# A change to a kernel

A Trainium2 kernel in Tile. Each change is traced through the code before it is run; then its result is given, and at the end why.

## The inputs

From the reference program:

~~~python
D_MODEL = 1024
BATCH = 1
SEQ = 1024
DEPTH = 1
HEAD_DIM = 64
NA_HEADS = 8
NA_WIDTH = NA_HEADS * HEAD_DIM
NA_KR_MAX = 8
NA_KC = 16
GRID_W = 64
WG_HEADS = 8
WG_KV_HEADS = 2
WG_WIDTH = WG_HEADS * HEAD_DIM
WG_KV_WIDTH = WG_KV_HEADS * HEAD_DIM
WINDOW = 128
WG_BLOCK = 128
N_EXPERTS = 16
EC_CAPACITY_FACTOR = 2
D_FF = 2048
IN_SPLITS = (NA_WIDTH, NA_WIDTH, NA_WIDTH, WG_WIDTH, WG_KV_WIDTH, WG_KV_WIDTH, D_MODEL, D_MODEL)
IN_WIDTH = sum(IN_SPLITS)
LN_EPS = 1e-5
DN_ALPHA = (2 * DEPTH) ** 0.25
DN_BETA = (8 * DEPTH) ** -0.25
NEG_INF = -1e30
kernel_name = "hybrid_natten_wgqa_ecmoe_deepnorm"
_drawn_inputs = setup_inputs
def setup_inputs(seed: int = 0) -> dict:
    key = jax.random.key(seed)
    ks = jax.random.split(key, 17)
    f = jnp.float32
    nrm = lambda k, shape, s: jax.random.normal(k, shape, f) * s
    L = DEPTH
    return {
        "x": nrm(ks[0], (BATCH, SEQ, D_MODEL), 1.0),
        "w_in": nrm(ks[1], (L, D_MODEL, IN_WIDTH), D_MODEL ** -0.5),
        "b_in": nrm(ks[2], (L, IN_WIDTH), 0.01),
        "rpb": nrm(ks[3], (L, NA_HEADS, 2 * NA_KR_MAX - 1, 2 * NA_KC - 1), 0.02),
        "sink": nrm(ks[4], (L, WG_HEADS), 0.5),
        "w_branch_a": nrm(ks[5], (L, NA_WIDTH, D_MODEL), DN_BETA * NA_WIDTH ** -0.5),
        "w_branch_b": nrm(ks[6], (L, WG_WIDTH, D_MODEL), DN_BETA * WG_WIDTH ** -0.5),
        "w_out": nrm(ks[7], (L, D_MODEL, D_MODEL), DN_BETA * D_MODEL ** -0.5),
        "ln1_g": 1.0 + nrm(ks[8], (L, D_MODEL), 0.02),
        "ln1_b": nrm(ks[9], (L, D_MODEL), 0.01),
        "w_router": nrm(ks[10], (L, D_MODEL, N_EXPERTS), D_MODEL ** -0.5),
        "w_gate": nrm(ks[11], (L, N_EXPERTS, D_MODEL, D_FF), D_MODEL ** -0.5),
        "w_up": nrm(ks[12], (L, N_EXPERTS, D_MODEL, D_FF), D_MODEL ** -0.5),
        "w_down": nrm(ks[13], (L, N_EXPERTS, D_FF, D_MODEL), DN_BETA * D_FF ** -0.5),
        "ln2_g": 1.0 + nrm(ks[14], (L, D_MODEL), 0.02),
        "ln2_b": nrm(ks[15], (L, D_MODEL), 0.01),
    }
def setup_inputs(seed=0):
    import zlib
    import numpy as np
    out = dict(_drawn_inputs(seed))
    spreads = {}
    factors = {'b_in': 8.0,
     'rpb': 43.795,
     'sink': 8.0,
     'ln1_g': 2.751,
     'ln1_b': 5.488,
     'ln2_g': 8.262,
     'ln2_b': 16.474}
    for name, (base, spread) in spreads.items():
        noise = np.random.default_rng([zlib.crc32(name.encode()), seed]).standard_normal(out[name].shape)
        drawn = base * np.exp(spread * noise) if base else spread * noise
        out[name] = __import__('jax').numpy.asarray(drawn.astype(out[name].dtype))
    for name, factor in factors.items():
        out[name] = (out[name] * factor).astype(out[name].dtype)
    return out
~~~

## The kernel

This version passes the check below. Parts that the changes do not touch are left out, as marked.

~~~python
from contextlib import ExitStack
import concourse.bass as bass
import concourse.tile as tile
from concourse import mybir
from concourse._compat import with_exitstack
from concourse.masks import make_identity
F32 = mybir.dt.float32
F32R = mybir.dt.float32r
I32 = mybir.dt.int32
U32 = mybir.dt.uint32
AF = mybir.ActivationFunctionType
ALU = mybir.AluOpType
PSUM = bass.MemoryType.PSUM
DRAM = bass.MemoryType.DRAM
P = 128
S = 1024
D = 1024
KD = D // P
HD = 64
GRID = 64
E = 16
CAP = 128
DFF = 2048
ALPHA = 2.0 ** 0.25
EPS = 1e-5
# ... lines 26 to 31 stand in the diff
N1 = 5
TX = (0, 1, 2, 4, 5)
UJ = 3
EXTRA = {7: (("hh", 1), ("yt", 1)), 9: (("hsh", 1), ("hsl", 1)), 10: (("xsh", 2), ("xsl", 2))}
WAIT = (7, 9, 10)
NA = 5
ZB = 2
SEQ = [0, 0, 0, 0, 0, 1, 0, 1, 1]
for t in range(2, 8):
    SEQ += [t, t - 1, t, t - 1, t, t - 1]
# ... lines 42 to 47 left out
def encoder_block(ctx, tc, x, w_in, b_in, rpb, sink, w_branch_a, w_branch_b, w_out, ln1_g, ln1_b,
                  w_router, w_gate, w_up, w_down, ln2_g, ln2_b, out):
    nc = tc.nc
    x2 = x.rearrange("b s d -> (b s) d")
    out2 = out.rearrange("b s d -> (b s) d")
    win = w_in.rearrange("l d e -> (l d) e")
    wa2 = w_branch_a.rearrange("l d e -> (l d) e")
    wb2 = w_branch_b.rearrange("l d e -> (l d) e")
    wo2 = w_out.rearrange("l d e -> (l d) e")
    wr2 = w_router.rearrange("l d e -> (l d) e")
    drm = ctx.enter_context(tc.tile_pool(name="drm", bufs=1, space=DRAM))
# ... lines 59 to 65 stand in the diff
    stat = ctx.enter_context(tc.tile_pool(name="stat", bufs=4))
    def f32(ap):
        return ap.bitcast(F32)
    ident = cst.tile([P, P], F32, name="ident")
    make_identity(nc, ident)
    p1 = ctx.enter_context(ExitStack())
    wp = p1.enter_context(tc.tile_pool(name="wp", bufs=2, side="right"))
    def wchunk(src, shape):
        raw = wp.tile(shape, F32, name="wraw", tag="wraw", bufs=3)
        nc.sync.dma_start(raw, src)
        hi = wp.tile(shape, F32R, name="whi", tag="whi")
        nc.scalar.activation(hi, raw, AF.Copy)
        lo = wp.tile(shape, F32R, name="wlo", tag="wlo")
        nc.vector.tensor_tensor(lo, raw, f32(hi), op=ALU.subtract)
        return hi, lo
    def w_in_raw(c):
        raw = wp.tile([P, KD, P], F32, name="wraw", tag="wraw", bufs=3)
        nc.sync.dma_start(raw, win[:, c * P:(c + 1) * P].rearrange("(k p) e -> p k e", p=P))
        return raw
    def w_in_split(raw):
        hi = wp.tile([P, KD, P], F32R, name="whi", tag="whi")
        nc.scalar.activation(hi, raw, AF.Copy)
        lo = wp.tile([P, KD, P], F32R, name="wlo", tag="wlo")
        nc.vector.tensor_tensor(lo, raw, f32(hi), op=ALU.subtract)
        return hi, lo
    att = p1.enter_context(ExitStack())
    pp = att.enter_context(tc.tile_pool(name="pp", bufs=2, space=PSUM))
    acp = att.enter_context(tc.tile_pool(name="acp", bufs=1))
# ... lines 94 to 102 stand in the diff
    ctx.enter_context(tc.manual_schedule(engines={mybir.EngineType.PE}))
    xT = {}
    for h in range(2):
        for part in ("hi", "lo"):
            xT[part, h] = xp.tile([P, KD, 512], F32R, name="xT" + part + str(h))
    def x_load(t):
        xt = qkv.tile([P, D], F32, name="xt", tag="k", bufs=6)
        nc.sync.dma_start(xt, x2[t * P:(t + 1) * P, :])
        return xt
    def x_tile(xt, t):
        for h in range(2):
            pt = ptp.tile([P, 4, P], F32, name="pt")
            for j in range(4):
                nc.tensor.transpose(pt[:, j, :], xt[:, (4 * h + j) * P:(4 * h + j + 1) * P], ident)
            sl = slice((t % 4) * P, (t % 4 + 1) * P)
            dst = xT["hi", t // 4][:, 4 * h:4 * h + 4, sl]
            nc.scalar.activation(dst, pt, AF.Copy)
            nc.vector.tensor_tensor(xT["lo", t // 4][:, 4 * h:4 * h + 4, sl], pt, f32(dst), op=ALU.subtract)
    held = {}
    wq, raws = [], []
    def load_raw(n):
        while len(raws) < n and wq:
            c = wq.pop(0)
            raws.append((c, w_in_raw(c)))
    def fetch():
        load_raw(1)
        if raws:
            c, raw = raws.pop(0)
# ... lines 131 to 137 stand in the diff
    load_raw(1)
    xts += [x_load(t) for t in range(4, 6)]
    with tc.manual_schedule(engines={mybir.EngineType.Activation, mybir.EngineType.DVE}):
        for t in range(4):
            x_tile(xts[t], t)
        fetch()
    xts += [x_load(t) for t in range(6, 8)]
    fetch()
    bps = ptp.tile([P, 4, P], F32, name="pt")
    nc.tensor.transpose(bps[:, 0, :34], brow, ident[:34, :34])
    bcol = acp.tile([P, 34], F32, name="bcol")
    nc.vector.tensor_copy(bcol, bps[:, 0, :34])
    def proj(c, nh):
        hi, lo = held["w", c]
        ps = pp.tile([P, 512], F32, name="pj")
        n = 0
        for a, part in ((hi, "hi"), (hi, "lo"), (lo, "hi")):
            for k in range(KD):
                nc.tensor.matmul(ps, a[:, k, :], xT[part, nh][:, k, :], start=(n == 0), stop=(n == 3 * KD - 1))
# ... lines 157 to 189 stand in the diff
            held[key] = ([qkv.tile([P, S], F32R, name="khh", tag="k", bufs=6) for _ in range(2)],
                         [qkv.tile([P, S], F32R, name="kll", tag="k", bufs=6) for _ in range(2)])
# ... lines 192 to 198 stand in the diff
            yield
# ... lines 200 to 223 stand in the diff
        gt = evp.tile([P, 512], F32, name="gt", tag="e")
        nc.scalar.activation(gt, ps, AF.Identity, bias=bcol[:, c:c + 1])
        nc.sync.dma_start(g_d[(c - 18) * P:(c - 17) * P, nh * 512:(nh + 1) * 512], gt)
    queue, later, cur, done = [], [], [None], set()
    def fill(n):
        while n:
            if cur[0] is None:
                if not queue:
                    break
                f, a = queue.pop(0)
                if a[-1] == 0:
                    fetch()
                cur[0] = f(*a)
            try:
                next(cur[0])
            except StopIteration:
                cur[0] = None
                continue
            n -= 1
            for it in list(later):
                it[0] -= 1
                if it[0] <= 0:
                    later.remove(it)
                    it[1]()
        if not queue and cur[0] is None:
            while later:
                later.pop(0)[1]()
# ... lines 251 to 257 stand in the diff
        vB = held["vB"]
        kb0, kb1 = max(n - 1, 0), min(n + 1, 7)
        nk = kb1 - kb0 + 1
        off = (kb0 - n + 1) * P
        W = nk * P
        o = {}
        def scores(g0):
            if g0 == 0:
                o["mx"] = stat.tile([P, 4], F32, name="mx")
                o["st"] = stat.tile([P, 4, 4], F32, name="st")
                o["s"] = spp.tile([P, 4, 384], F32, name="sB", tag="s")
            ps = psc.tile([P, 2, 512], F32, name="sc")
            for g in (g0, g0 + 1):
                q = held["qB", kv, g // 2][g % 2, n // 4][:, (n % 4) * P:(n % 4 + 1) * P]
                for i, kk in enumerate((kBh[kv], kBl[kv])):
                    nc.tensor.matmul(ps[:, g - g0, :W], q, kk[:, kb0 * P:(kb1 + 1) * P], start=(i == 0), stop=(i == 1))
            for g in (g0, g0 + 1):
                nc.vector.tensor_tensor_reduce(out=o["s"][:, g, :W], in0=ps[:, g - g0, :W],
                                               in1=wgt[kv][:, g, off:off + W], scale=0.125, scalar=BIG,
                                               op0=ALU.add, op1=ALU.max, accum_out=o["mx"][:, g:g + 1])
        def soft():
            mx, st, sS = o["mx"], o["st"], o["s"]
            sk = sinkb[:, 4 * kv:4 * kv + 4]
            nc.vector.tensor_tensor(mx, mx, sk, op=ALU.max)
            nc.vector.tensor_scalar(st[:, 0], mx, -1.0, None, op0=ALU.mult)
            nc.vector.tensor_tensor(st[:, 1], sk, mx, op=ALU.subtract)
            nc.scalar.activation(st[:, 1], st[:, 1], AF.Exp)
            for g in range(4):
                nc.scalar.activation(sS[:, g, :W], sS[:, g, :W], AF.Exp, bias=st[:, 0, g:g + 1],
                                     accum_out=st[:, 2, g:g + 1])
            nc.vector.tensor_tensor(st[:, 2], st[:, 2], st[:, 1], op=ALU.add)
            nc.vector.reciprocal(st[:, 3], st[:, 2])
            for g in range(4):
                nc.gpsimd.tensor_scalar(sS[:, g, :W], sS[:, g, :W], st[:, 3, g:g + 1], 1.0,
                                        op0=ALU.mult, op1=ALU.mult)
        def turn(b):
            if b == 0:
                o["pT"] = prp.tile([P, 3, 2, 512], F32R, name="pTB", tag="pt")
            if b >= nk:
                return
            pT = o["pT"]
            pt = ptp.tile([P, 4, P], F32, name="pt")
            for g in range(4):
                nc.tensor.transpose(pt[:, g, :], o["s"][:, g, b * P:(b + 1) * P], ident)
            ptf = pt.rearrange("p g q -> p (g q)")
            nc.scalar.activation(pT[:, b, 0, :], ptf, AF.Copy)
            nc.vector.tensor_tensor(pT[:, b, 1, :], ptf, f32(pT[:, b, 0, :]), op=ALU.subtract)
        def out_():
            pT = o["pT"]
            po = pvp.tile([P, 512], F32, name="po")
            for b in range(nk):
                kb = kb0 + b
                for i in range(2):
                    nc.tensor.matmul(po, vB[kb // 4][:, kb % 4, kv, :], pT[:, b, i, :],
                                     start=(b == 0 and i == 0), stop=(b == nk - 1 and i == 1))
            p2 = po.rearrange("p (a r q) -> p a r q", r=2, q=P)
            y = evp.tile([P, 2, P], F32, name="yB", tag="e")
            for half in range(2):
                tmp = evp.tile([P, 2, P], F32, name="ytmp", tag="e")
                u, q = half * HD, (1 - half) * HD
                nc.scalar.activation(tmp[u:u + HD], p2[q:q + HD, :, half, :], AF.Copy)
                nc.vector.tensor_tensor(y[u:u + HD], p2[u:u + HD, :, half, :], tmp[u:u + HD], op=ALU.add)
            nc.scalar.dma_start(
# ... lines 321 to 405 stand in the diff
    for t in range(4, 8):
        fill(6)
        x_tile(xts[t], t)
    fill(24)
    sinkb = acp.tile([P, 8], F32, name="sinkb")
    nc.scalar.dma_start(sinkb, bass.AP(tensor=sink.tensor, offset=sink.offset, ap=[[0, P], [1, 8]]))
    dist = evp.tile([P, 384], F32, name="dist", tag="e")
    nc.gpsimd.iota(dist, pattern=[[1, 384]], base=-P, channel_multiplier=-1,
                   allow_small_or_imprecise_dtypes=True)
    nc.vector.scalar_tensor_tensor(dist, dist, -1.0, dist, op0=ALU.mult, op1=ALU.max)
    far = evp.tile([P, 384], F32, name="far", tag="e")
    nc.vector.tensor_scalar(far, dist, float(P), 8.0 * NEG, op0=ALU.is_gt, op1=ALU.mult)
    wgt = []
    for kv in range(2):
        t = tbp.tile([P, 4, 384], F32, name="wgt", tag="tb")
        for g in range(4):
# ... lines 422 to 449 stand in the diff
    q1 = [(q_unit, (("qB", 1, c), 14 + c, nh)) for nh in range(2) for c in range(2)]
    na0 = qkv_units(0)
    queue += G(6) + q1 + na0[2:] + G(2) + na0[:2] + G(2)
    for i in range(3):
        q = qkv_units(i + 1)
        queue += q[:2] + q[4:] + G(2) + q[2:4] + G(2)
    queue += list(g0)
# ... lines 457 to 470 stand in the diff
                        held["tab", h] = na_table(h)
            if k[0] == "w":
                while any((("qB", k[1], c), k[2] // 4) not in done for c in range(2)):
                    fill(1)
                st = wg_steps(*k[1:])
            else:
                while any(((m, k[1]), nh) not in done for m in "qkv" for nh in range(2)):
                    fill(1)
                st = na_steps(*k[1:])
        seq, heads, turns = [], list(st[0]) if st else [], list(prev[1]) if prev else []
        while heads or turns:
            seq += [heads.pop(0)] if heads else []
# ... lines 483 to 489 stand in the diff
    rt = ctx.enter_context(tc.tile_pool(name="rt", bufs=1, reuse_waits="tile"))
    rawb = ctx.enter_context(tc.tile_pool(name="rawb", bufs=1, reuse_waits="tile"))
    mid = ctx.enter_context(ExitStack())
    mxp = mid.enter_context(tc.tile_pool(name="mxp", bufs=1, reuse_waits="tile"))
    yhp = mid.enter_context(tc.tile_pool(name="yhp", bufs=1, reuse_waits="tile"))
    br = mid.enter_context(ExitStack())
    gp = br.enter_context(tc.tile_pool(name="gp", bufs=5, reuse_waits="tile"))
    wos = p1.enter_context(tc.tile_pool(name="wos", bufs=4, side="right", reuse_waits="tile"))
    zp = br.enter_context(tc.tile_pool(name="zp", bufs=6, space=PSUM, reuse_waits="tile"))
    mix = []
    for i, part in enumerate(("h", "l")):
        big = [rawb.tile([P, 2048], F32R, name="mixa" + part, tag="raw" + str(NA + 2 * i + u)) for u in range(2)]
        mix.append([[big[d // 4][:, (d % 4) * 512:(d % 4 + 1) * 512] for d in range(8)],
                    [mxp.tile([P, 512], F32R, name="mixb" + part + str(d)) for d in range(8)]])
    yT = {}
    for nm, src in (("b", yb_d), ("a", ya_d)):
        yT[nm] = [[yhp.tile([P, S], F32R, name="y" + part, tag="y" + nm + part + str(k)) for k in range(4)]
                  for part in ("h", "l")]
    def y_load(nm, src):
# ... lines 509 to 516 stand in the diff
        wbr[nm] = wchunk(src[:, d * P:(d + 2) * P].rearrange("(k p) e -> p k e", p=P), [P, 4, 2 * P])
    sg = {}
    def gate(nm, d):
        o, src = (8, wb2) if nm == "b" else (0, wa2)
        if d % 2 == 0:
            w_load(nm, src, d)
        sg[nm, d] = gp.tile([P, S], F32, name="sg", tag="g")
        nc.sync.dma_start(sg[nm, d], g_d[(o + d) * P:(o + d + 1) * P, :])
        nc.scalar.activation(sg[nm, d], sg[nm, d], AF.Sigmoid)
    def branch(nm, d):
        cs = slice((d % 2) * P, (d % 2 + 1) * P)
        g = sg[nm, d]
        for nh in range(2):
            sl = slice(nh * 512, (nh + 1) * 512)
            hi, lo = wbr[nm]
            z = zp.tile([P, 512], F32, name="z")
            n = 0
            for a, u in ((hi, 0), (lo, 0), (hi, 1)):
                for k in range(4):
                    nc.tensor.matmul(z, a[:, k, cs], yT[nm][u][k][:, sl], start=(n == 0), stop=(n == 11))
                    n += 1
            nc.vector.tensor_tensor(g[:, sl], g[:, sl], z, op=ALU.mult)
            if nm == "a":
                nc.gpsimd.tensor_tensor(g[:, sl], g[:, sl], sg["b", d][:, sl], op=ALU.add)
                nc.scalar.activation(mix[0][nh][d], g[:, sl], AF.Copy)
                nc.vector.tensor_tensor(mix[1][nh][d], g[:, sl], f32(mix[0][nh][d]), op=ALU.subtract)
# ... lines 543 to 546 left out
    def wo_split(k):
        nm = "b" if k < 4 else "a"
        hi, lo = (yhp.tile([P, D], F32R, name="wo" + part, tag="y" + nm + part + str(k % 4)) for part in ("h", "l"))
        nc.scalar.activation(hi, wor[k], AF.Copy)
        nc.vector.tensor_tensor(lo, wor[k], f32(hi), op=ALU.subtract)
        return hi, lo
    gate("b", 0)
    y_load("a", ya_d)
    for d in range(0, 8, 2):
        work = [(nm, d + u) for u in range(2) for nm in ("b", "a")]
# ... lines 557 to 559 left out
        if d == 6:
            work = [(nm, d + u) for nm in ("b", "a") for u in range(2)]
        for nm, u in work:
            if (nm, u) not in sg:
                gate(nm, u)
# ... lines 565 to 567 left out
        for w in work:
# ... lines 569 to 575 left out
    lnc = mid.enter_context(tc.tile_pool(name="lnc", bufs=1, reuse_waits="tile"))
    lnp = mid.enter_context(tc.tile_pool(name="lnp", bufs=2, reuse_waits="tile"))
    lps = mid.enter_context(tc.tile_pool(name="lps", bufs=2, space=PSUM, reuse_waits="tile"))
    rawa = ctx.enter_context(tc.tile_pool(name="rawa", bufs=1, side="right", reuse_waits="tile"))
    count = [0, 0, 0, 0]
    def rawslot():
# ... lines 582 to 584 left out
        return pool.tile([P, 2048], F32, name="raw", tag="raw" + str(i))
    HALF = slice(0, 1024), slice(1024, 2048)
    def load(src, parts=1):
        raw = rawslot()
        r, w = raw.rearrange("p (a b) -> p a b", a=src.shape[1]), src.shape[1] // parts
        for j in range(0, src.shape[1], w):
            nc.sync.dma_start(r[:, j:j + w], src[:, j:j + w])
        return [(raw, slice(0, 2048))] if parts == 1 else [(raw[:, sl], sl) for sl in HALF]
    def load_into(i, after):
        raws = [mtp.tile([P, KD, P], F32, name=n + "raw", tag=n, bufs=b).rearrange("p k d -> p (k d)") for n, b in EXTRA[i]]
        for j, raw in enumerate(raws):
            if after is not None:
                nc.vector.tensor_copy(raw[:, :1], after)
            nc.sync.dma_start(raw, first[i][:, j])
        ahead[i] = list(zip(raws, HALF))
    def gu_src(src, e, f, c):
        return src[0, e, c * 512:(c + 1) * 512, f * 1024:(f + 1) * 1024].rearrange("(k p) f -> p k f", p=P)
    pools = []
    ahead = {}
    def brow_of(pool, v, name):
        t = pool.tile([P, D], F32, name=name)
        nc.scalar.dma_start(t, bass.AP(tensor=v.tensor, offset=v.offset, ap=[[0, P], [1, D]]))
# ... lines 607 to 614 left out
    srt = [lnc.tile([r, P], F32, name="srt" + str(i)) for i, r in enumerate((80, 80, 48, 48, E, E, 48))]
# ... lines 616 to 622 left out
    def norm_rest(stt):
        nc.vector.bn_aggr(stt[:, 12:14], stt[:, :12].rearrange("p (c k) -> p c k", k=6))
        nc.vector.tensor_scalar(stt[:, 14:15], stt[:, 13:14], EPS, None, op0=ALU.add)
        nc.gpsimd.tensor_tensor(stt[:, 15:16], stt[:, 14:15], mhalf, op=ALU.pow)
    def norm(z, stt, g, b, o, eng):
        norm_stats(z, stt)
        nc.vector.tensor_scalar(z, z, stt[:, 12:13], stt[:, 15:16], op0=ALU.subtract, op1=ALU.mult)
        nc.vector.tensor_tensor(z, z, g, op=ALU.mult)
        eng.tensor_tensor(o, z, b, op=ALU.add)
    def bitonic(a, b, n, d):
        while d:
# ... lines 634 to 637 left out
            yield
        return a
    def sort(x, y, n):
        for r in range(8):
# ... lines 642 to 646 left out
            yield
        for h, op in ((0, ALU.max), (1, ALU.min)):
            nc.vector.scalar_tensor_tensor(x[:n, 64 * h:64 * h + 64], y[:n, 64:], -1.0, y[:n, :64], op0=ALU.mult, op1=op)
        yield
        return (yield from bitonic(x, y, n, 32))
    def put(dst, q, p, sign):
        for h in range(2):
            sl = slice(64 * h, 64 * h + 64)
            nc.vector.tensor_scalar(dst[q:q + E, sl], p[:, sl], sign * (1.0 - 2.0 * h), None, op0=ALU.mult)
    def merge(n):
        b = srt[5] if held["top"] is srt[4] else srt[4]
        nc.vector.scalar_tensor_tensor(b, n, -1.0, held["top"][:E], op0=ALU.mult, op1=ALU.max)
        held["top"] = yield from bitonic(b, srt[9 - srt.index(b)], E, 64)
    def top_sets(t):
        mov = srt[6]
        if t == 2:
            a = held["top"] = yield from sort(srt[0], srt[1], 80)
            for q in (32, 64):
                nc.vector.tensor_copy(mov[:E], a[q:q + E])
                yield from merge(mov[:E])
# ... lines 667 to 682 left out
    def out_tile(t):
# ... lines 684 to 688 left out
        po = [lps.tile([P, 512], F32, name="po1", tag="po1", bufs=4) for _ in range(2)]
# ... lines 690 to 721 left out
    def route_tile(t, h1):
        hT = [lnp.tile([P, 4, P], F32, name="hT" + str(h), bufs=1) for h in range(2)]
        for h in range(2):
            pt = lps.tile([P, 4, P], F32, name="pt1", tag="pt1", bufs=3)
# ... lines 726 to 783 left out
    mps = moe.enter_context(tc.tile_pool(name="mps", bufs=2, space=PSUM, reuse_waits="tile"))
    BF16 = mybir.dt.bfloat16
    iot = rt.tile([P, P], F32, name="iot")
    nc.gpsimd.iota(iot, pattern=[[1, P]], base=0, channel_multiplier=-1, allow_small_or_imprecise_dtypes=True)
# ... lines 788 to 791 left out
    out_ = rt.tile([P, 8, E], F32, name="outs")
# ... lines 793 to 795 left out
    nc.gpsimd.iota(slots, pattern=[[1, P]], base=0, channel_multiplier=0, allow_small_or_imprecise_dtypes=True)
# ... lines 797 to 800 left out
    nc.gpsimd.iota(pid, pattern=[[0, 1]], base=0, channel_multiplier=1, allow_small_or_imprecise_dtypes=True)
# ... lines 802 to 809 left out
    tmp = iot.rearrange("p (t e) -> p t e", t=8)
    def rank(e0, e1):
        es, n = slice(e0, e1), e1 - e0
        a, thr_b, cm, pr = aff[:, :, es], pb[:, 0:1, es].to_broadcast([P, 8, n]), cmp[:, :, :, es], prod[:, :, :, es]
# ... lines 814 to 864 left out
    rawp = moe.enter_context(tc.tile_pool(name="rawp", bufs=1, reuse_waits="tile"))
    hlp = moe.enter_context(tc.tile_pool(name="hlp", bufs=1, reuse_waits="tile"))
    mtp = moe.enter_context(tc.tile_pool(name="mtp", bufs=1, reuse_waits="tile"))
    rtp = moe.enter_context(tc.tile_pool(name="rtp", bufs=2, reuse_waits="tile"))
# ... lines 869 to 871 left out
        ahead[i] = load(first[i])
# ... lines 873 to 875 left out
    def halves(src, parts=1):
        n = src.shape[1] // 2
        return [(src[:, n * h:n * (h + 1)], parts) for h in range(2)]
    def down_src(s, c):
        r0 = (s % 2) * 1024 + c * 512
        return w_down[0, s // 2, r0:r0 + 512, :].rearrange("(k p) d -> p k d", p=P)
    plan = []
    for s in range(2 * E + 1):
# ... lines 884 to 890 left out
        for c in range(2 if s < 2 * E else 0):
            if s < 2 * E - 1:
                plan += halves(gu_src(w_up, e, f, c))
            else:
                c0 = f * 1024 + c * 512
# ... lines 896 to 899 left out
        hi = hlp.tile([P, 2048], F32R, name="mhi", tag="hi", bufs=LH + 1)
        for src, sl in raws:
# ... lines 902 to 904 left out
    def split_lo(u):
        raws, hi = part[u]
        lo = hlp.tile([P, 2048], F32R, name="mlo", tag="lo", bufs=LL + 1)
        for src, sl in raws:
# ... lines 909 to 919 left out
    def split_half(src, hi, lo, h):
        pt = mps.tile([P, 4, P], F32, name="mt")
# ... lines 922 to 934 left out
        for j, (hi, lo) in enumerate(w):
# ... lines 936 to 942 left out
        for j, (hi, lo) in enumerate(w, j0):
# ... lines 944 to 948 left out
    def down(s):
# ... lines 950 to 958 left out
        if f == 1:
            gt, idx, _ = st8["ch", e]
            if e == E - 1:
                st8["y"] = [a.rearrange("p k d -> p (k d)") for a in pair("xs", 2)]
                for b in range(2):
                    hi, lo = (a[:, b * 512:(b + 1) * 512] for a in st8["y"])
# ... lines 965 to 1048 left out
        nc.sync.dma_start(dst, bass.AP(tensor=v.tensor, offset=v.offset, ap=[[0, P], [1, D]]))
# ... lines 1050 to 1061 left out
        for h, sl in enumerate(halves):
            nc.tensor.matmul(z[h], ident, accs[t][:, sl], start=True, stop=False)
        for h, sl in enumerate(halves):
# ... lines 1065 to 1077 left out
        for h, sl in enumerate(halves):
# ... lines 1079 to 1086 left out
        for sl in halves if t not in TX else [slice(0, D)]:
# ... lines 1088 to 1099 left out
def kernel(**inputs):
# ... lines 1101 to 1107 left out
    for name in _INS:
        a = _np.ascontiguousarray(inputs[name])
        arrays[f"in_{name}_dram"] = a
        args.append(nc.dram_tensor(f"in_{name}_dram", a.shape, _mybir.dt.from_np(a.dtype), kind="ExternalInput").ap())
    for i, (shape, dtype) in enumerate(_OUTS):
        dt = _mybir.dt.from_np(_np.dtype(dtype))
        args.append(nc.dram_tensor(f"out_{i}_dram", shape, dt, kind="ExternalOutput").ap())
# ... lines 1115 to 1119 left out
~~~

## The check

Each version is built for the chip and then run in the instruction-level simulator with its race detector on. The run must end, and the outputs must be finite and agree with the reference within bounds. A version can fail by a data race, a semaphore race, a deadlock, NaN or inf, wrong values, a read of memory that it has not written, or a refusal by the build. The simulator fills memory that was never written with NaN and refuses most reads of bytes that still belong to an earlier tile. Tile gives a tile its slot at its first write; tiles of one tag take their slots in the order in which the code first writes them, while other ready work may be reordered; a deadlock over slots is found when the kernel is built.

## Change 1, to the kernel above

~~~diff
--- before.py
+++ after.py
@@ -26,6 +26,8 @@
 NEG = -1e30
 BIG = -3.0e38
 FILL = 5
+FILA = 7
+RB = 31 * 16
 LH, LL = 3, 2
 RAW = 13
 BG = 2
@@ -59,7 +61,7 @@
     ya_d = drm.tile([512, S], F32, name="ya_d")
     yb_d = drm.tile([512, S], F32, name="yb_d")
     g_d = drm.tile([2 * D, S], F32, name="g_d")
-    rp_d = drm.tile([8, GRID, 15 * P], F32, name="rp_d")
+    rp_d = drm.tile([2, 16, 8, RB], F32, name="rp_d")
     h_d = drm.tile([S, D], F32, name="h_d")
     acc_d = drm.tile([S, D], F32, name="acc_d")
     cst = ctx.enter_context(tc.tile_pool(name="cst", bufs=1))
@@ -94,9 +96,10 @@
     xp = att.enter_context(tc.tile_pool(name="xp", bufs=1))
     tbp = att.enter_context(tc.tile_pool(name="tbp", bufs=2))
     qkv = att.enter_context(tc.tile_pool(name="qkv", bufs=1))
+    vtp = att.enter_context(tc.tile_pool(name="vtp", bufs=1))
     spp = att.enter_context(tc.tile_pool(name="spp", bufs=2))
     prp = att.enter_context(tc.tile_pool(name="prp", bufs=2))
-    evp = att.enter_context(tc.tile_pool(name="evp", bufs=4))
+    evp = att.enter_context(tc.tile_pool(name="evp", bufs=3))
     psc = att.enter_context(tc.tile_pool(name="psc", bufs=1, space=PSUM))
     ptp = att.enter_context(tc.tile_pool(name="ptp", bufs=3, space=PSUM))
     pvp = att.enter_context(tc.tile_pool(name="pvp", bufs=1, space=PSUM))
@@ -131,7 +134,7 @@
             held["w", c] = w_in_split(raw)
         load_raw(1)
     order = [16, 17, 12, 13]
-    brow = acp.tile([34, P], F32, name="brow")
+    brow = evp.tile([34, P], F32, name="brow", tag="e")
     nc.scalar.dma_start(brow, b_in.rearrange("l (c p) -> (l c) p", p=P))
     xts = [x_load(t) for t in range(4)]
     wq += order
@@ -157,33 +160,31 @@
                 n += 1
                 yield ps
     def na_table(h):
-        t = tbp.tile([P, 23, GRID], F32, name="nat", tag="tb")
-        for r in range(2):
-            base = rp_d[h]
-            src = bass.AP(tensor=base.tensor, offset=base.offset + (1 - r) * P + 63,
-                          ap=[[15 * P - 1, GRID], [P, 14], [1, GRID]])
-            nc.gpsimd.dma_start(t[r * GRID:(r + 1) * GRID, :14, :], src)
-        nc.vector.scalar_tensor_tensor(t[:, :14, :], t[:, :14, :], 8.0,
-                                       cwin[:, None, :].to_broadcast([P, 14, GRID]),
-                                       op0=ALU.mult, op1=ALU.add)
-        nc.gpsimd.tensor_copy(t[:, 14:, :], t[:, 2:11, :])
-        nc.gpsimd.memset(t[0:GRID, 22, :], 8.0 * NEG)
-        nc.gpsimd.memset(t[GRID:, 14, :], 8.0 * NEG)
+        t = tbp.tile([P, 896], F32, name="nat", tag="tb")
+        for kind, c0, o, w in ((0, 7, 0, 384), (1, 15, 384, 256), (1, 7, 640, 256)):
+            base = rp_d[kind, 0, h]
+            for c in range(8):
+                src = bass.AP(tensor=base.tensor, offset=base.offset + (c0 - c) * 16, ap=[[8 * RB, 16], [1, w]])
+                nc.gpsimd.dma_start(t[c * 16:(c + 1) * 16, o:o + w], src)
         return t
-    def kside(ps, c, half, khh, kll, sl):
+    def by_column(ap, nh):
+        return ap.rearrange("p (c r) -> p r c", r=16)[:, 8 * nh:8 * nh + 8, :]
+    def by_row(ap):
+        return ap.rearrange("p (r c) -> p r c", c=GRID)
+    def kside(ps, c, half, khh, kll, view, src_view):
         lo, hi = half * HD, (half + 1) * HD
-        src, b = ps[lo:hi], bcol[lo:hi, c:c + 1]
+        src, b = src_view(ps[lo:hi]), bcol[lo:hi, c:c + 1]
         for o in (half, 1 - half):
-            nc.scalar.activation(khh[o * HD:(o + 1) * HD, sl], src, AF.Identity, bias=b)
+            nc.scalar.activation(view(khh[o * HD:(o + 1) * HD]), src, AF.Identity, bias=b)
         for o in range(2):
-            nc.vector.scalar_tensor_tensor(kll[o * HD:(o + 1) * HD, sl], src, b, f32(khh[lo:hi, sl]),
+            nc.vector.scalar_tensor_tensor(view(kll[o * HD:(o + 1) * HD]), src, b, f32(view(khh[lo:hi])),
                                            op0=ALU.add, op1=ALU.subtract)
-    def qside(ps, c, half, qs):
+    def qside(src, c, half, qs, view):
         lo, hi = half * HD, (half + 1) * HD
         o = 1 - half
-        src, b = ps[lo:hi], bcol[lo:hi, c:c + 1]
-        nc.scalar.activation(qs[lo:hi], src, AF.Identity, bias=b)
-        nc.vector.scalar_tensor_tensor(qs[o * HD:(o + 1) * HD], src, b, f32(qs[lo:hi]),
+        b = bcol[lo:hi, c:c + 1]
+        nc.scalar.activation(view(qs[lo:hi]), src, AF.Identity, bias=b)
+        nc.vector.scalar_tensor_tensor(view(qs[o * HD:(o + 1) * HD]), src, b, f32(view(qs[lo:hi])),
                                        op0=ALU.add, op1=ALU.subtract)
     def k_unit(key, c, nh):
         if nh == 0:
@@ -192,7 +193,11 @@
         for ps in proj(c, nh):
             yield
         for half in range(2):
-            kside(ps, c, half, held[key][0][half], held[key][1][half], slice(nh * 512, (nh + 1) * 512))
+            if key == "kB":
+                v, sv = lambda ap: ap[:, nh * 512:(nh + 1) * 512], lambda ap: ap
+            else:
+                v, sv = lambda ap: by_column(ap, nh), by_row
+            kside(ps, c, half, held[key][0][half], held[key][1][half], v, sv)
         done.add((key, nh))
     def q_unit(key, c, nh):
         for ps in proj(c, nh):
@@ -200,24 +205,45 @@
         for half in range(2):
             qs = qkv.tile([P, 512], F32R, name="qs", tag="q", bufs=8)
             held.setdefault(key, {})[half, nh] = qs
-            qside(ps, c, half, qs)
+            qside(ps[half * HD:(half + 1) * HD], c, half, qs, lambda ap: ap)
         done.add((key, nh))
+    def qa_unit(key, c, nh):
+        if nh == 0:
+            held[key] = {(half, g): qkv.tile([P, 512], F32R, name="qs", tag="q", bufs=8)
+                         for half in range(2) for g in range(2)}
+        for ps in proj(c, nh):
+            yield
+        for half in range(2):
+            for g in range(2):
+                src = by_row(ps[half * HD:(half + 1) * HD])[:, :, 32 * g:32 * g + 32]
+                qside(src, c, half, held[key][half, g], lambda ap: by_column(ap, nh))
+        done.add((key, nh))
+    def v_split(key, vt, j0, last):
+        pt = ptp.tile([P, 4, P], F32, name="pt")
+        for j in range(4):
+            nc.tensor.transpose(pt[:, j, :], vt[:, (j0 + j) * P:(j0 + j + 1) * P], ident)
+        v = qkv.tile([P, 4, 2, P], F32R, name="vs", tag="v", bufs=4)
+        p4 = pt.rearrange("p t (h d) -> p t h d", h=2)
+        nc.scalar.activation(v[:, :, :, :HD], p4, AF.Copy)
+        nc.vector.tensor_tensor(v[:, :, :, HD:], p4, f32(v[:, :, :, :HD]), op=ALU.subtract)
+        held.setdefault(key, []).append(v)
+        done.update(last)
     def v_unit(key, c, nh):
         for ps in proj(c, nh):
             yield
         vt = evp.tile([P, 512], F32, name="vt", tag="e")
         nc.scalar.activation(vt, ps, AF.Identity, bias=bcol[:, c:c + 1])
-        def finish():
-            pt = ptp.tile([P, 4, P], F32, name="pt")
-            for j in range(4):
-                nc.tensor.transpose(pt[:, j, :], vt[:, j * P:(j + 1) * P], ident)
-            v = qkv.tile([P, 4, 2, P], F32R, name="vs", tag="v", bufs=4)
-            p4 = pt.rearrange("p t (h d) -> p t h d", h=2)
-            nc.scalar.activation(v[:, :, :, :HD], p4, AF.Copy)
-            nc.vector.tensor_tensor(v[:, :, :, HD:], p4, f32(v[:, :, :, :HD]), op=ALU.subtract)
-            held.setdefault(key, []).append(v)
-            done.add((key, nh))
-        later.append([8, finish])
+        later.append([8, lambda: v_split(key, vt, 0, [(key, nh)])])
+    def va_unit(key, c, nh):
+        if nh == 0:
+            held["vt", key] = vtp.tile([P, S], F32, name="vta")
+        vt = held["vt", key]
+        for ps in proj(c, nh):
+            yield
+        nc.scalar.activation(by_column(vt, nh), by_row(ps), AF.Identity, bias=bcol[:, c:c + 1])
+        if nh:
+            later.append([8, lambda: v_split(key, vt, 0, [(key, 0)])])
+            later.append([14, lambda: v_split(key, vt, 4, [(key, 1)])])
     def g_unit(c, nh):
         for ps in proj(c, nh):
             yield
@@ -251,7 +277,7 @@
     def units(f, *a):
         return [(f, a + (nh,)) for nh in range(2)]
     def qkv_units(i):
-        return units(q_unit, ("q", i), i) + units(k_unit, ("k", i), 4 + i) + units(v_unit, ("v", i), 8 + i)
+        return units(qa_unit, ("q", i), i) + units(k_unit, ("k", i), 4 + i) + units(va_unit, ("v", i), 8 + i)
     gates = [u for d in range(8) for c in (18 + d, 26 + d) for u in units(g_unit, c)]
     def wg_steps(kv, n):
         kBh, kBl = held["kB"]
@@ -321,85 +347,74 @@
                 yb_d[2 * kv * P:2 * (kv + 1) * P, n * P:(n + 1) * P].rearrange("(a p) t -> p a t", p=P), y)
         return ([lambda: scores(0), lambda: (scores(2), soft())], [lambda: turn(0), lambda: turn(1), lambda: turn(2)],
                 out_)
-    def na_rows(j):
-        r0 = [min(max(2 * j + r - 4, 0), 8) for r in range(2)]
-        return r0[0], r0[1] + 8 - r0[0]
-    def na_steps(i, half, pr):
+    def na_steps(i, half, quad):
         kAh, kAl = held["k", i]
         vA = held["v", i]
         tab = held["tab", 2 * i + half]
-        tiles = (2 * pr, 2 * pr + 1)
-        info = [na_rows(j) for j in tiles]
-        kt0 = info[0][0] // 2
-        kts = [[b // 2 + u for u in range((n + 1) // 2)] for b, n in info]
-        nkt = kts[1][-1] - kt0 + 1
+        span = {b: (max(b - 1, 0), min(b + 1, 7)) for b in range(4 * quad, 4 * quad + 4)}
+        use, off = [], 0
+        for kt in range(max(4 * quad - 1, 0), min(4 * quad + 4, 7) + 1):
+            g = [b - 4 * quad for b in span if span[b][0] <= kt <= span[b][1]]
+            use.append((kt, g[0], len(g), off))
+            off += len(g) * P
         o = {}
-        def scores(a):
-            if a == 0:
-                o["s"] = spp.tile([P, 2, 640], F32, name="sA", tag="s")
-            j = tiles[a]
-            b, n = info[a]
-            W = n * GRID
-            ps = psc.tile([P, 1024], F32, name="sc")
-            cut = [(0, W // 2), (512, W // 2)] if n == 9 else [(0, W)]
-            pos = b * GRID
-            q = held["q", i][half, j // 4][:, (j % 4) * P:(j % 4 + 1) * P]
-            for c, w in cut:
+        def scores(g0):
+            if g0 == 0:
+                o["mx"] = stat.tile([P, 4], F32, name="mx")
+                o["st"] = stat.tile([P, 4, 4], F32, name="st")
+                o["s"] = spp.tile([P, 4, 384], F32, name="sA", tag="s")
+            ps = psc.tile([P, 2, 512], F32, name="sc")
+            for g in (g0, g0 + 1):
+                k0, k1 = span[4 * quad + g]
+                q = held["q", i][half, quad][:, g * P:(g + 1) * P]
                 for u, kk in enumerate((kAh[half], kAl[half])):
-                    nc.tensor.matmul(ps[:, c:c + w], q, kk[:, pos:pos + w], start=(u == 0), stop=(u == 1))
-                pos += w
-            s = o["s"][:, a, :]
-            st = stat.tile([P, 4], F32, name="sta")
-            if n == 9:
-                i0 = ps.rearrange("p (c w) -> p c w", c=2)[:, :, :W // 2]
-                i1 = tab[:, 14:, :].rearrange("p u c -> p (u c)").rearrange("p (c w) -> p c w", c=2)
-                so = s[:, :W].rearrange("p (c w) -> p c w", c=2)
-                nc.gpsimd.memset(s[:, W:640], 0.0)
-            else:
-                u0 = b - 2 * j + 6
-                i0 = ps[:, :W]
-                i1 = tab[:, u0:u0 + 8, :].rearrange("p u c -> p (u c)")
-                so = s[:, :W]
-            nc.vector.tensor_tensor_reduce(out=so, in0=i0, in1=i1, scale=0.125, scalar=BIG,
-                                           op0=ALU.add, op1=ALU.max, accum_out=st[:, 0:1])
-            nc.vector.tensor_scalar(st[:, 1:2], st[:, 0:1], -1.0, None, op0=ALU.mult)
-            nc.scalar.activation(s[:, :W], s[:, :W], AF.Exp, bias=st[:, 1:2], accum_out=st[:, 2:3])
-            nc.vector.reciprocal(st[:, 3:4], st[:, 2:3])
-            nc.gpsimd.tensor_scalar(s[:, :W], s[:, :W], st[:, 3:4], 1.0, op0=ALU.mult, op1=ALU.mult)
-        def turn(a):
-            if a == 0:
-                o["pT"] = prp.tile([P, 6, 2, 2 * P], F32R, name="pTA", tag="pt")
-            pT, s = o["pT"], o["s"][:, a, :]
-            u = 0
-            while u < len(kts[a]):
-                k0 = kts[a][u] - kt0
-                m = min(4, len(kts[a]) - u)
-                pt = ptp.tile([P, 4, P], F32, name="pt")
-                for w in range(m):
-                    nc.tensor.transpose(pt[:, w, :], s[:, (u + w) * P:(u + w + 1) * P], ident)
-                hi = pT[:, k0:k0 + m, 0, a * P:(a + 1) * P]
-                nc.scalar.activation(hi, pt[:, :m, :], AF.Copy)
-                nc.vector.tensor_tensor(pT[:, k0:k0 + m, 1, a * P:(a + 1) * P], pt[:, :m, :], f32(hi),
-                                        op=ALU.subtract)
-                u += m
+                    nc.tensor.matmul(ps[:, g - g0, :(k1 - k0 + 1) * P], q, kk[:, k0 * P:(k1 + 1) * P], start=(u == 0),
+                                     stop=(u == 1))
+            for g in (g0, g0 + 1):
+                b = 4 * quad + g
+                t0, W = (384, 256) if b == 0 else (640, 256) if b == 7 else (0, 384)
+                nc.vector.tensor_tensor_reduce(out=o["s"][:, g, :W], in0=ps[:, g - g0, :W], in1=tab[:, t0:t0 + W],
+                                               scale=0.125, scalar=BIG, op0=ALU.add, op1=ALU.max,
+                                               accum_out=o["mx"][:, g:g + 1])
+        def soft():
+            mx, st, sS = o["mx"], o["st"], o["s"]
+            nc.vector.tensor_scalar(st[:, 0], mx, -1.0, None, op0=ALU.mult)
+            W = [(span[b][1] - span[b][0] + 1) * P for b in span]
+            for g in range(4):
+                nc.scalar.activation(sS[:, g, :W[g]], sS[:, g, :W[g]], AF.Exp, bias=st[:, 0, g:g + 1],
+                                     accum_out=st[:, 2, g:g + 1])
+            nc.vector.reciprocal(st[:, 3], st[:, 2])
+            for g in range(4):
+                nc.gpsimd.tensor_scalar(sS[:, g, :W[g]], sS[:, g, :W[g]], st[:, 3, g:g + 1], 1.0,
+                                        op0=ALU.mult, op1=ALU.mult)
+        def turn(n):
+            if n == 0:
+                o["pT"] = prp.tile([P, 2, 11 * P], F32R, name="pTA", tag="pt")
+            kt, g0, m, at = use[n]
+            pT = o["pT"]
+            pt = ptp.tile([P, 4, P], F32, name="pt")
+            for j in range(m):
+                w = (kt - span[4 * quad + g0 + j][0]) * P
+                nc.tensor.transpose(pt[:, j, :], o["s"][:, g0 + j, w:w + P], ident)
+            ptf = pt[:, :m, :].rearrange("p g q -> p (g q)")
+            hi = pT[:, 0, at:at + m * P]
+            nc.scalar.activation(hi, ptf, AF.Copy)
+            nc.vector.tensor_tensor(pT[:, 1, at:at + m * P], ptf, f32(hi), op=ALU.subtract)
         def out_():
             pT = o["pT"]
             po = pvp.tile([P, 512], F32, name="po")
-            both = [k for k in range(nkt) if all(kt0 + k in kts[a] for a in range(2))]
-            rest = [(k, a) for k in range(nkt) for a in range(2) if k not in both and kt0 + k in kts[a]]
-            work = [(k, slice(0, 2 * P)) for k in both] + [(k, slice(a * P, (a + 1) * P)) for k, a in rest]
-            for w, (k, sl) in enumerate(work):
-                kt = kt0 + k
+            for w, (kt, g0, m, at) in enumerate(use):
                 for u in range(2):
-                    nc.tensor.matmul(po[:, sl], vA[kt // 4][:, kt % 4, half, :], pT[:, k, u, sl],
-                                     start=(w == 0 and u == 0), stop=(w == len(work) - 1 and u == 1))
+                    nc.tensor.matmul(po[:, g0 * P:(g0 + m) * P], vA[kt // 4][:, kt % 4, half, :],
+                                     pT[:, u, at:at + m * P], start=(w == 0 and u == 0),
+                                     stop=(w == len(use) - 1 and u == 1), skip_group_check=True)
             c, q = half * HD, (1 - half) * HD
-            tmp = evp.tile([P, 2 * P], F32, name="ytmp", tag="e")
-            y = evp.tile([P, 2 * P], F32, name="yA", tag="e")
-            nc.scalar.activation(tmp[c:c + HD], po[q:q + HD, :2 * P], AF.Copy)
-            nc.vector.tensor_tensor(y[c:c + HD], po[c:c + HD, :2 * P], tmp[c:c + HD], op=ALU.add)
-            nc.scalar.dma_start(ya_d[i * P + c:i * P + c + HD, pr * 2 * P:(pr + 1) * 2 * P], y[c:c + HD])
-        return [lambda: scores(0), lambda: scores(1)], [lambda: turn(0), lambda: turn(1)], out_
+            tmp = evp.tile([P, 512], F32, name="ytmp", tag="e")
+            y = evp.tile([P, 512], F32, name="yA", tag="e")
+            nc.scalar.activation(tmp[c:c + HD], po[q:q + HD], AF.Copy)
+            nc.vector.tensor_tensor(y[c:c + HD], po[c:c + HD], tmp[c:c + HD], op=ALU.add)
+            nc.scalar.dma_start(ya_d[i * P + c:i * P + c + HD, quad * 512:(quad + 1) * 512], y[c:c + HD])
+        return ([lambda: scores(0), lambda: (scores(2), soft())], [lambda n=n: turn(n) for n in range(5)], out_)
     queue += units(k_unit, "kB", 16) + units(v_unit, "vB", 17) + units(q_unit, ("qB", 0, 0), 12) \
         + units(q_unit, ("qB", 0, 1), 13)
     cur[0] = queue[0][0](*queue.pop(0)[1])
@@ -422,28 +437,19 @@
             nc.vector.scalar_tensor_tensor(t[:, g, :], dist, -8.0 * 2.0 ** -(4 * kv + g + 1), far,
                                            op0=ALU.mult, op1=ALU.add)
         wgt.append(t)
-    cwin = acp.tile([P, GRID], F32, name="cwin")
-    cneg = acp.tile([P, GRID], F32, name="cneg")
-    ctmp = acp.tile([P, GRID], F32, name="ctmp")
-    cq = acp.tile([P, 1], F32, name="cq")
-    for r in range(2):
-        nc.gpsimd.iota(cq[r * GRID:(r + 1) * GRID], pattern=[[0, 1]], base=0, channel_multiplier=1,
-                       allow_small_or_imprecise_dtypes=True)
-    nc.vector.tensor_scalar(cq, cq, -8.0, 0.0, op0=ALU.add, op1=ALU.max)
-    nc.vector.tensor_scalar(cq, cq, float(GRID - 16), None, op0=ALU.min)
-    nc.gpsimd.iota(ctmp, pattern=[[1, GRID]], base=0, channel_multiplier=0,
-                   allow_small_or_imprecise_dtypes=True)
-    nc.vector.tensor_scalar(ctmp, ctmp, cq, None, op0=ALU.subtract)
-    nc.vector.tensor_scalar(cwin, ctmp, 0.0, 8.0 * NEG, op0=ALU.is_lt, op1=ALU.mult)
-    nc.vector.tensor_scalar(cneg, ctmp, 15.0, 8.0 * NEG, op0=ALU.is_gt, op1=ALU.mult)
-    nc.vector.tensor_add(cwin, cwin, cneg)
-    for h in range(8):
-        rp = prp.tile([GRID, 15, P], F32, name="rp", tag="pt")
-        nc.gpsimd.memset(rp, 0.0)
-        nc.gpsimd.dma_start(rp[:, :, 48:79],
-                            bass.AP(tensor=rpb.tensor, offset=rpb.offset + h * 15 * 31,
-                                    ap=[[0, GRID], [31, 15], [1, 31]]))
-        nc.gpsimd.dma_start(rp_d[h], rp.rearrange("c a b -> c (a b)"))
+    rp = prp.tile([P, 3, RB], F32, name="rp", tag="pt")
+    nc.gpsimd.memset(rp[:, 0, :], NEG)
+    for r in range(16):
+        r0 = min(max(r - 4, 0), 8)
+        nc.gpsimd.dma_start(rp[r * 8:(r + 1) * 8, 0, r0 * 31:(r0 + 8) * 31],
+                            bass.AP(tensor=rpb.tensor, offset=rpb.offset + (r0 - r + 7) * 31,
+                                    ap=[[15 * 31, 8], [1, 8 * 31]]))
+    wide = rp[:, 2, :].rearrange("p (c r) -> p c r", r=16)
+    nc.vector.tensor_scalar(wide, rp[:, 0, :].rearrange("p (r c) -> p c r", c=31), 8.0, None, op0=ALU.mult)
+    nc.gpsimd.memset(rp[:, 1, :], 8.0 * NEG)
+    nc.gpsimd.tensor_copy(rp[:, 1, 7 * 16:23 * 16], rp[:, 2, 7 * 16:23 * 16])
+    for kind in range(2):
+        nc.gpsimd.dma_start(rp_d[kind].rearrange("r h x -> (r h) x"), rp[:, 1 + kind, :])
     g0 = iter(gates)
     def G(n):
         return [next(g0) for _ in range(n)]
@@ -457,14 +463,13 @@
     wq.extend([a[1] if f is not g_unit else a[0] for f, a in queue if a[-1] == 0 and a[-2] not in (17, 12, 13)])
     fill(24 * 6)
     steps = [("w", kv, n) for kv in range(2) for n in range(8)]
-    steps += [("n", i, half, pr) for i in range(4) for half in range(2) for pr in range(4)]
+    steps += [("n", i, half, quad) for i in range(4) for half in range(2) for quad in range(2)]
     prev = prev2 = None
-    F = FILL
     for x in range(len(steps) + 2):
         st = None
         if x < len(steps):
             k = steps[x]
-            for ahead in (3, 0):
+            for ahead in (1, 0):
                 if x + ahead < len(steps) and steps[x + ahead][0] == "n":
                     h = 2 * steps[x + ahead][1] + steps[x + ahead][2]
                     if ("tab", h) not in held:
@@ -483,7 +488,7 @@
             seq += [turns.pop(0)] if turns else []
         for f in seq + ([prev2[2]] if prev2 else []):
             f()
-            fill(F if x > 1 else 2 * F)
+            fill(2 * FILL if x <= 1 else FILA if x < len(steps) and steps[x][0] == "n" else FILL)
         prev2, prev = prev, st
     fill(10 ** 6)
     att.close()
@@ -509,8 +514,11 @@
         for k in range(4):
             raw = gp.tile([P, S], F32, name="yraw", tag="g")
             nc.sync.dma_start(raw, src[k * P:(k + 1) * P, :])
-            nc.scalar.activation(yT[nm][0][k], raw, AF.Copy)
-            nc.vector.tensor_tensor(yT[nm][1][k], raw, f32(yT[nm][0][k]), op=ALU.subtract)
+            s0, hi, lo = raw, yT[nm][0][k], yT[nm][1][k]
+            if nm == "a":
+                s0, hi, lo = raw.rearrange("p (c r) -> p r c", r=16), by_row(hi), by_row(lo)
+            nc.scalar.activation(hi, s0, AF.Copy)
+            nc.vector.tensor_tensor(lo, s0, f32(hi), op=ALU.subtract)
     y_load("b", yb_d)
     wbr = {}
     def w_load(nm, src, d):
~~~

### Trace

1. The diff, hunk by hunk.
 - Constants: `FILA = 7` and `RB = 31 * 16` are added. `rp_d` becomes `[2, 16, 8, RB]`.
 - Pools: `vtp` (bufs 1) is new, `evp` goes from 4 to 3 buffers, and `brow` moves to `evp` tag "e".
 - `na_table` becomes 24 DMAs into `[P, 896]`.
 - `kside`/`qside` take views. `qa_unit`, `va_unit` and `v_split` are new, touching tags "q" (8), "v" (4), `vta`, and the PSUM tags `pj` and `pt`.
 - `na_steps` is rewritten for quads, touching `sc`, `po`, "s", "pt", "mx" and "st".
 - Setup: `cwin` and its helpers go, and one `rp` tile fills `rp_d`.
 - Step loop: 16 "n" steps, table lookahead 1, and new fill counts.
 - `y_load`: branch "a" is read permuted.

2. Does the block geometry cover the attention window? The grid is 16 rows by 64 columns and tokens are reordered to c*16+r, so block b holds columns 8b..8b+7. An interior window is c-8..c+7. For c=8b it starts at 8b-8, and for c=8b+7 it ends at 8b+14, so it lies in blocks b-1..b+1. Columns 0..7 use 0..15 (blocks 0,1) and columns 56..63 use 48..63 (blocks 6,7). `span` gives exactly these, so coverage holds.

3. Table contents. For row r, `r0 = min(max(r-4,0),8)`, and the source row starts at `r0 - r + 7`: r=0 gives 7 (rows 7..14), r=8 gives 3, r=15 gives 0. All lie inside 15 rows. The remainder of plane 0 holds NEG from the memset. Plane 2 is the transpose times 8. Plane 1 is 8*NEG except offsets 7..22, which are dc = -8..7, the interior window.
 Reading: interior key column x has dc = x-8-c, index x+7-c, matching `c0 = 7`. Block 0 has index x-c+15, matching `c0 = 15`. Block 7 has x+7-c. The worst end is 15*16+256 = 496 = RB, exactly inside the row. Partition c*16+r receives row stride 8*RB, which matches the query order. Every byte of `t` (384+256+256 = 896) is written, and every plane of `rp_d` is written by the two DMAs first.

4. Do the column views match the projections? `by_column(khh, nh)` is `[p, 8, 64]` over rows 8nh.., and `by_row(ps)` is `[p, 8, 64]`. For q, `by_column` of 512 is `[p, 8, 32]`, and the source slice `32*g:32*g+32` agrees. nh 0 and 1 together fill every element, and steps start only after `done` has both. In `kside` and `qside` the DVE operation has one PSUM tensor and one SBUF tensor, with the scalar `bcol[lo:hi]` on the same partitions as the SBUF input. The Trainium skill's quadrant hang needs two SBUF tensor inputs in different quadrants, so it does not apply.

5. `use` by hand. Quad 0: kt 0 → g 0,1; 1 → 0,1,2; 2 → 1,2,3; 3 → 2,3; 4 → 3. Quad 1: kt 3 → 0; 4 → 0,1; 5 → 0..2; 6 → 1..3; 7 → 2,3. Both have 5 entries and 11 blocks, which fits `11 * P` and `turn(n)` for five n. The transposes read `s` at offsets inside the written W; a 256-wide edge never reads past 256.

6. Is `po` right with one `start` and partial column ranges? In quad 1 the first matmul writes columns 0..127 and clears the bank's bits. kt 4 then adds on 0..127 and overwrites 128..255. The PSUM page of the Trainium skill states that a matmul without `first_mm` adds where the bit is set and overwrites where it is clear, per column, and that `first_mm` clears the whole bank. One group lives in that bank, so all four blocks come out right. The effect of `skip_group_check=True` is not printed.

7. Softmax: max, exp and sum cover all four g through `accum_out`. The bias table carries 8*rpb and 8*NEG under scale 0.125, so masked logits are near -1e30 and exponentiate to 0. No row is wholly masked.

8. SBUF total per partition.
 - `wp`: 12288+8192+8192 = 28672.
 - `xT`: 65536.
 - `qkv`: 24576+16384+16384 = 57344.
 - `tbp` 12288; `spp` 12288; `prp` 24576 (set by `pTB`); `evp` 3*2048 = 6144; `vtp` 4096.
 - `stat` 384 for `mx` and `st`; `acp` (bcol, sinkb) about 192; `ident` 512.
 The sum is 212032 against about 208 KiB (taken as 212992). Growth of 4096 is offset by 2048 (`evp`), 512 (`brow`), about 800 (window tiles) and 128 (`sta`). It fits with 960 bytes left. PSUM stays 2+2+3+1 = 8 banks.

9. Slots: could a unit run too early and stall PE? Each unit is 24 yields. The wg phase gives 20+50+14*30 = 490, and 20 units (480) precede the i=1 units.
 - "q": `qa` 0 first writes at 408; kv 1's nh 0 tiles free in x=11 (340..370). `qa` 1 writes at 504, and nh 1 tiles free in x=15, before 490. `qa` 2 writes at 744, with i=0's last scores at x=19 (644).
 - "v": `va` 0 splits at 344 and 350 into the two free slots. `va` 1 splits at 584 and 590 and needs the last `vB` user, the `out_` of step 15. x=16 runs six functions at 7 (490 to 532), and x=17 reaches that `out_` at 532+49 = 581, just ahead. A split three yields sooner would only park one `pt` of three while that `out_` still follows. `va` 2 splits at 824, with step 19's `out_` at 805; `va` 3 at 1064, with step 23's at 1029.
 - "k": k1 writes at 648, k0's half 0 being finished in x=17. k2 writes at 888 and k3 at 1128, their sources being freed in x=21 and x=25 (980).
 - `vta`: freed at 350, next written at 552.
 No cycle results. i=3's wait for k3 at x=28 (1148 against 1152) is met by `fill(1)`.

10. Can three "e" buffers deadlock? Only `vt` of vB and `brow` have PE readers. `brow` is transposed before `dist` exists. `dist` and `far` are spent on DVE before `fill(24 * 6)` starts vB, whose split comes 8 yields later and long before any `out_`. The others (`gt`, `y`, `ytmp`) are released by DVE or DMA.

11. Tables: `na_table(0)` at x=15 takes `wgt[0]`'s slot, last read in x=7. Table 1 at x=17 takes `wgt[1]`'s, last read in x=15. Table 2 at x=19 takes table 0's, last read in x=17. All fit two buffers with lookahead 1.

12. `y_load("a")`: `ya_d` columns are c*16+r. The view "p (c r) -> p r c" written through `by_row(hi)` restores row order, and `lo` uses the same views. `F`, `cwin` and `na_rows` have no reader left in the printed lines.

13. Weighing: nothing found fails. The riskiest access is the partially covered `po` accumulation, closed by the single `start` at `w == 0 and u == 0` plus the written-bit rule. The next is the 960-byte margin in SBUF, which the printed pools satisfy. The forecast is a pass.

Verdict before the run: it passes the check (chance of passing: 85 in 100).

### Result

The version passed the check.

## Why change 1 passed

A near version was refused by the build:

~~~text
ValueError: Not enough space for pool "evp" with 8 kb per partition, max_allocated=0 in MemoryType.SB. There was 5.65625 kb per partition left
  Pool allocated at kernel.py:102
  line 1124, in kernel: encoder_block(tc, *args)
~~~

From that version to this one:

~~~diff
--- before.py
+++ after.py
@@ -100,5 +100,5 @@
     spp = att.enter_context(tc.tile_pool(name="spp", bufs=2))
     prp = att.enter_context(tc.tile_pool(name="prp", bufs=2))
-    evp = att.enter_context(tc.tile_pool(name="evp", bufs=4))
+    evp = att.enter_context(tc.tile_pool(name="evp", bufs=3))
     psc = att.enter_context(tc.tile_pool(name="psc", bufs=1, space=PSUM))
     ptp = att.enter_context(tc.tile_pool(name="ptp", bufs=3, space=PSUM))
@@ -135,5 +135,5 @@
         load_raw(1)
     order = [16, 17, 12, 13]
-    brow = acp.tile([34, P], F32, name="brow")
+    brow = evp.tile([34, P], F32, name="brow", tag="e")
     nc.scalar.dma_start(brow, b_in.rearrange("l (c p) -> (l c) p", p=P))
     xts = [x_load(t) for t in range(4)]
~~~

The tightest place is SBUF space. The change adds `vtp`, whose `vta` tile takes 4096 bytes per partition. Two lines pay for 2560 bytes of that (2048 and 512): `evp` with `bufs=3`, and `brow = evp.tile([34, P], F32, name="brow", tag="e")`.

The near version kept `bufs=4` and left `brow` in `acp`. Its message says pool "evp" needs 8 kb with 5.65625 kb left, that is 8192 against 5792 bytes. Moving `brow` out of `acp` returns 128 * 4 = 512 bytes, so 6304 are left; three buffers of 2048 take 6144. The pool fits with 160 bytes over, and the pools opened after it up to `att.close()` are PSUM.

Neither edit is enough alone by this count (not run): three buffers miss 5792 by 352 bytes, and four miss 6304 by 1888. The deciding rule, that a pool must fit in what remains when it is allocated, comes from the message.

Sharing tag "e" stays safe because the code reads `brow` in its transpose before it first writes `dist`, the next tile of that tag. The partial-column `po` sums hold by the PSUM page of the Trainium skill: without `first_mm` a matmul adds where the bit is set and overwrites where it is clear.

The trace in hindsight. The forecast was right. Steps 6 and 8 carried it.

Step 8 is false in "It fits with 960 bytes left", which step 13 repeats as "the 960-byte margin". The message gives 5792 + 512 - 6144 = 160 bytes. The listed pools do add up to 212032, so 800 bytes lie outside the step's limit of 212992 or its list; no printed line names them. The conclusion that the pools fit survives.

The effect of `skip_group_check=True`, left open in step 6, is settled only as far as the build and the simulator accept it. Nothing here was run on a chip.

To carry over. When a change adds an SBUF pool to a nearly full kernel, add up the bytes left at the last SBUF pool and count both its buffer number and each tile moved into it; a margin of a few hundred bytes from a hand sum is not proof.
